# A change to a kernel

A Trainium2 kernel in Tile for eight cores. Each change is traced through the code before it is run; then its result is given, and at the end why.

## The inputs

From the reference program:

~~~python
D_MODEL = 1024
BATCH = 1
SEQ = 1024
DEPTH = 1
N_META = 16
GRID_W = 64
EXPAND = 2
D_MIX = EXPAND * D_MODEL
GLA_WIDTH = D_MIX // 2
GLA_HEADS = 4
GLA_DV = GLA_WIDTH // GLA_HEADS
GLA_DK = GLA_DV // 2
GLA_KEY_WIDTH = GLA_HEADS * GLA_DK
GLA_GATE_RANK = 16
GLA_TAU = 16.0
GLA_CHUNK = 64
NA_WIDTH = D_MIX - GLA_WIDTH
NA_HEAD_DIM = 64
NA_HEADS = NA_WIDTH // NA_HEAD_DIM
NA_WIN_H_MAX = 8
NA_WIN_W = 16
RMS_EPS = 1e-6
IN_SPLIT_WIDTHS = (GLA_KEY_WIDTH, GLA_KEY_WIDTH, GLA_WIDTH, GLA_GATE_RANK, GLA_GATE_RANK, GLA_WIDTH,
                   NA_WIDTH, NA_WIDTH, NA_WIDTH, NA_WIDTH)
D_IN_PROJ = sum(IN_SPLIT_WIDTHS)
kernel_name = "hybrid_gla_natten_meta_encoder"
_drawn_inputs = setup_float32
def setup_float32(seed: int = 0) -> dict:
    key = jax.random.key(0)
    ks = jax.random.split(key, 16)
    f32 = jnp.float32
    nrm = lambda k, s, sc: jax.random.normal(k, s, f32) * sc
    return {
        "x": nrm(ks[0], (BATCH, SEQ, D_MODEL), 1.0),
        "meta_tokens": nrm(ks[1], (N_META, D_MODEL), 1.0),
        "norm_g": 1.0 + nrm(ks[2], (DEPTH, D_MODEL), 0.02),
        "w_in": nrm(ks[3], (DEPTH, D_MODEL, D_IN_PROJ), D_MODEL ** -0.5),
        "w_decay_fwd": nrm(ks[4], (DEPTH, GLA_GATE_RANK, GLA_KEY_WIDTH), GLA_GATE_RANK ** -0.5),
        "b_decay_fwd": nrm(ks[5], (DEPTH, GLA_KEY_WIDTH), 0.1),
        "w_decay_bwd": nrm(ks[6], (DEPTH, GLA_GATE_RANK, GLA_KEY_WIDTH), GLA_GATE_RANK ** -0.5),
        "b_decay_bwd": nrm(ks[7], (DEPTH, GLA_KEY_WIDTH), 0.1),
        "gla_out_norm_g": 1.0 + nrm(ks[8], (DEPTH, GLA_DV), 0.02),
        "q_norm_g": 1.0 + nrm(ks[9], (DEPTH, NA_HEAD_DIM), 0.02),
        "k_norm_g": 1.0 + nrm(ks[10], (DEPTH, NA_HEAD_DIM), 0.02),
        "rpb": nrm(ks[11], (DEPTH, NA_HEADS, 2 * NA_WIN_H_MAX - 1, 2 * NA_WIN_W - 1), 0.02),
        "meta_bias": nrm(ks[12], (DEPTH, NA_HEADS, N_META), 0.02),
        "w_out": nrm(ks[13], (DEPTH, D_MIX, D_MODEL), D_MIX ** -0.5),
    }
def setup_float32(seed=0):
    import zlib
    import numpy as np
    out = dict(_drawn_inputs(seed))
    spreads = {}
    factors = {'norm_g': 3.417,
     'b_decay_fwd': 4.758,
     'b_decay_bwd': 4.898,
     'gla_out_norm_g': 7.612,
     'q_norm_g': 8.0,
     'k_norm_g': 8.0,
     'rpb': 8.0,
     'meta_bias': 8.0}
    for name, (base, spread) in spreads.items():
        noise = np.random.default_rng([zlib.crc32(name.encode()), seed]).standard_normal(out[name].shape)
        drawn = base * np.exp(spread * noise) if base else spread * noise
        out[name] = __import__('jax').numpy.asarray(drawn.astype(out[name].dtype))
    for name, factor in factors.items():
        out[name] = (out[name] * factor).astype(out[name].dtype)
    return out
def setup_inputs():
    return {k: jnp.asarray(v).astype(jnp.bfloat16) for k, v in setup_float32(0).items()}
~~~

## The kernel

This version passes the check below.

~~~python
from contextlib import ExitStack
import ml_dtypes
import numpy as np
import concourse.bass as bass
import concourse.tile as tile
from concourse import mybir
from concourse.libnrt import PhysicalAddress, get_dma_mask_from_physical, logical_to_physical_core_id
from concourse.masks import make_identity
BF = mybir.dt.bfloat16
F32 = mybir.dt.float32
U16 = mybir.dt.uint16
ACT = mybir.ActivationFunctionType
OP = mybir.AluOpType
AX = mybir.AxisListType
NEG = -1.0e30
GROUP = [list(range(8))]
C8 = ("core_a", "core_b", "hbm")
C4 = ("core_a", "core_b")
def input_shard_spec():
    return {
        "w_decay_fwd": (None, None, C4),
        "b_decay_fwd": (None, C4),
        "w_decay_bwd": (None, None, C4),
        "b_decay_bwd": (None, C4),
        "gla_out_norm_g": (None, "hbm"),
        "rpb": (None, C8, None, None),
        "meta_bias": (None, C8, None),
    }
def _na_masks():
    out = np.zeros((2, 3, 128, 440), np.float32)
    for cb in range(2):
        for v, (q0, k0, nr) in enumerate(((0, 0, 8), (4, 0, 11), (12, 8, 8))):
            for qr in range(4):
                r = q0 + qr
                rs = min(max(r - 4, 0), 8)
                for qc in range(32):
                    c = cb * 32 + qc
                    cs = min(max(c - 8, 0), 48)
                    m = np.full((nr, 40), NEG, np.float32)
                    for i in range(nr):
                        if rs <= k0 + i < rs + 8:
                            lo = cs - cb * 24
                            m[i, lo:lo + 16] = 0.0
                    out[cb, v, qr * 32 + 31 - qc, :nr * 40] = m.reshape(-1)
    return out
def _consts():
    blk = np.zeros((128, 128), np.float32)
    blk[:64, :64] = 1.0 / 64
    blk[64:, 64:] = 1.0 / 64
    mf = np.zeros((128, 128), np.float32)
    mb = np.zeros((128, 128), np.float32)
    for j in range(128):
        for i in range(128):
            if i // 64 == j // 64:
                mf[j, i] = float(i >= j)
                mb[j, i] = float(i <= j)
    flip = np.zeros((128, 128), np.float32)
    for q in range(128):
        flip[q // 32 * 32 + 31 - q % 32, q] = 1.0
    rep = np.zeros((128, 128), np.float32)
    for p in range(128):
        rep[p % 32, p] = 1.0
    early = np.concatenate([blk, mf, mb, mf, mb, flip, rep], axis=1)
    return early, _na_masks().transpose(2, 0, 1, 3).reshape(128, -1)
def _rev(ap):
    (p, (st, n)) = ap.ap
    return bass.AP(ap.tensor, ap.offset + (n - 1) * st, [list(p), [-st, n]])
def kernel(tc, ins, outs):
    nc = tc.nc
    V, S, G, T = nc.vector, nc.scalar, nc.gpsimd, nc.tensor
    pid = nc.sync.partition_id()
    x, win, wout = ins["x"][0], ins["w_in"][0], ins["w_out"][0]
    c_early, c_masks = _consts()
    d_early = nc.inline_tensor(c_early.astype(ml_dtypes.bfloat16), name="cearly")
    d_masks = nc.inline_tensor(c_masks.astype(ml_dtypes.bfloat16), name="cmasks")
    d_pad = nc.dram_tensor("rpbpad", [30, 96], BF)
    d_v3 = nc.dram_tensor("v3", [2, 16, 40, 128], BF)
    with tc.sbuf_pool(name="c", bufs=1) as cp, tc.sbuf_pool(name="x", bufs=1) as xp, tc.sbuf_pool(name="r", bufs=2) as rp, ExitStack() as banks:
        S.preload_act_table_set("natural_log_exp_and_others")
        pp = banks.enter_context(tc.psum_pool(name="ps1", bufs=2, reuse_waits="tile"))
        def bank(tag, bufs):
            return lambda: pp.tile([128, 512], F32, name=tag, tag=tag, bufs=bufs)
        mm, yt, acct, tpb = bank("mm", 2), bank("y", 2), bank("u", 2), bank("tp", 2)
        def tpt():
            return tpb()[:].bitcast(BF)
        warm = cp.tile([128, 128], BF, name="warm")
        V.memset(warm[:], 0.0)
        wps = yt()
        for i in range(36):
            T.matmul(wps[:, 0:128], warm[:], warm[:], start=True, stop=True)
        ident = cp.tile([128, 128], BF, name="ident")
        make_identity(nc, ident[:])
        ones = cp.tile([128, 128], BF, name="ones")
        G.memset(ones[:], 1.0)
        mhalf = cp.tile([128, 4], F32, name="mhalf")
        G.memset(mhalf[:], -0.5)
        eps = cp.tile([128, 1], F32, name="eps")
        G.memset(eps[:], 1e-6)
        one = cp.tile([128, 1], F32, name="one")
        G.memset(one[:], 1.0)
        xm = cp.tile([16, 1024], BF, name="xm")
        xt = [xp.tile([128, 1024], BF, name=f"x{t}", offset=2048 * t) for t in range(8)]
        ngB = cp.tile([128, 1024], BF, name="ngB")
        uT = [cp.tile([128, 8, 512], BF, name=f"uT{c}") for c in range(2)]
        uTm = cp.tile([128, 8, 16], BF, name="uTm")
        cearly = cp.tile([128, 7 * 128], BF, name="cearly_s")
        def load_x(t):
            nc.sync.dma_start(out=xt[t][:], in_=x[t * 128:(t + 1) * 128, :])
        W = {}
        def load_w(name, off, n):
            w = cp.tile([128, 8, n], BF, name="w_" + name)
            nc.sync.dma_start(out=w[:], in_=win[:, bass.ds(off, n) if not isinstance(off, int) else slice(off, off + n)].rearrange("(k p) n -> p k n", p=128))
            W[name] = w
        hd = (pid // 2) * 128
        wv = cp.tile([128, 8, 256], BF, name="w_v")
        W["v"] = wv
        def load_v(i, off):
            nc.sync.dma_start(out=wv[:, :, i * 128:(i + 1) * 128], in_=win[:, bass.ds(pid * 128 + off, 128)].rearrange("(k p) n -> p k n", p=128))
        load_x(0)
        nc.sync.dma_start(out=ngB[:], in_=ins["norm_g"][0].unsqueeze(0).to_broadcast([128, 1024]))
        load_x(1)
        load_v(0, 1024)
        load_x(2)
        nc.sync.dma_start(out=xm[:], in_=ins["meta_tokens"][:, :])
        load_v(1, 5152)
        load_x(3)
        load_w("r", 2048, 32)
        load_x(4)
        wd2 = cp.tile([32, 256], BF, name="wd2")
        G.memset(wd2[:], 0.0)
        nc.sync.dma_start(out=wd2[0:16, 0:128], in_=ins["w_decay_fwd"][0])
        nc.sync.dma_start(out=wd2[16:32, 128:256], in_=ins["w_decay_bwd"][0])
        col = cp.tile([128, 6], BF, name="col")
        nc.sync.dma_start(out=col[:, 2:3], in_=ins["b_decay_fwd"][0].unsqueeze(1))
        nc.sync.dma_start(out=col[:, 3:4], in_=ins["b_decay_bwd"][0].unsqueeze(1))
        load_x(5)
        nc.sync.dma_start(out=cearly[:], in_=d_early[:, :])
        load_x(6)
        load_x(7)
        load_w("gk", hd + 512, 128)
        load_w("gq", hd + 0, 128)
        load_w("nk", pid * 128 + 4128, 128)
        load_w("nq", pid * 128 + 3104, 128)
        for i, (nm) in enumerate(("q_norm_g", "k_norm_g")):
            for hh in range(2):
                nc.sync.dma_start(out=col[64 * hh:64 * hh + 64, i:i + 1], in_=ins[nm][0].unsqueeze(1))
        nc.sync.dma_start(out=col[:, 4:5], in_=ins["gla_out_norm_g"][0].unsqueeze(1))
        colf = cp.tile([128, 8], F32, name="colf")
        V.tensor_scalar(colf[:, 2:4], col[:, 2:4], -1.0, None, OP.mult)
        V.tensor_copy(colf[:, 4:5], col[:, 4:5])
        V.tensor_copy(colf[:, 1:2], col[:, 1:2])
        V.tensor_scalar(colf[:, 0:1], col[:, 0:1], 0.125, None, OP.mult)
        wd = cp.tile([128, 2, 128], BF, name="wd")
        rpb_s = cp.tile([30, 96], BF, name="rpb_s")
        G.memset(rpb_s[:], 0.0)
        nc.sync.dma_start(out=rpb_s[:, 32:63], in_=ins["rpb"][0].rearrange("h d j -> (h d) j"))
        nc.sync.dma_start(out=d_pad[:, :], in_=rpb_s[:])
        masks = xp.tile([128, 2, 3, 440], BF, name="masks", offset=0)
        nc.sync.dma_start(out=masks[:].rearrange("p a b c -> p (a b c)"), in_=d_masks[:, :])
        Ub = [[cp.tile([128, 12, 40], BF, name=f"U{h}{cb}") for cb in range(2)] for h in range(2)]
        for h in range(2):
            for cb in range(2):
                for qr in range(4):
                    src = bass.AP(d_pad[:, :].tensor, h * 1440 + (3 - qr) * 96 + 16 - 8 * cb, [[1, 32], [96, 12], [1, 40]])
                    nc.sync.dma_start(out=Ub[h][cb][32 * qr:32 * qr + 32, :, :], in_=src)
        mbt = cp.tile([128, 2, 16], BF, name="mbt")
        nc.sync.dma_start(out=mbt[:].rearrange("p h m -> p (h m)"), in_=ins["meta_bias"][0].rearrange("h m -> (h m)").unsqueeze(0).to_broadcast([128, 32]))
        load_w("ng", pid * 128 + 6176, 128)
        load_w("gg", pid * 128 + 2080, 128)
        wo = cp.tile([128, 16, 1024], BF, name="wo")
        xres = cp.tile([128, 1024], BF, name="xres")
        m01 = cp.tile([128, 512], BF, name="m01")
        G.memset(m01[:], 1.0)
        G.memset(m01[:].rearrange("p (c i) -> p c i", i=64)[:, :, 0:1], 0.0)
        blk = cearly[:, 0:128]
        gmask = cearly[:, 128:640]
        def norm_x(xin, P, alt):
            ss = rp.tile([128, 1], F32, name="ss", bufs=4)
            junk = rp.tile([128, 1024], BF, name="junk", bufs=1)
            S.activation(junk[:P], xin[:], ACT.Square, scale=1.0 / 32, accum_out=ss[:P])
            rs = rp.tile([128, 1], F32, name="rs", bufs=4)
            S.activation(ss[:P], ss[:P], ACT.Ln, bias=eps[:P])
            S.activation(rs[:P], ss[:P], ACT.Exp, scale=-0.5)
            xs = rp.tile([128, 1024], BF, name="xs", bufs=3)
            if alt:
                xg = rp.tile([128, 1024], BF, name="xg", bufs=2)
                G.tensor_tensor(xg[:P], xin[:], ngB[:P], OP.mult)
                V.tensor_scalar(xs[:P], xg[:P], rs[:P], None, OP.mult)
            else:
                V.scalar_tensor_tensor(xs[:P], xin[:], rs[:P], ngB[:P], OP.mult, OP.mult)
            return xs
        def transpose_x(xs, P, outT):
            tp = tpt()
            for k in range(8):
                T.transpose(tp[:, k * 128:k * 128 + P], xs[:P, k * 128:(k + 1) * 128], ident[:P, :P])
            V.tensor_copy(outT, tp[:].rearrange("p (k n) -> p k n", k=8)[:, :, 0:P])
        def fm(name, c):
            ps = mm()
            n = 16 if c == 2 else 512
            u = uTm if c == 2 else uT[c]
            for k in range(8):
                T.matmul(ps[:, :n], W[name][:, k, :], u[:, k, :], start=k == 0, stop=k == 7)
            return ps, n
        knT = [cp.tile([128, n], BF, name=f"kn{i}") for i, n in enumerate((512, 512, 16))]
        qnT = [cp.tile([128, 512], BF, name=f"qn{i}") for i in range(2)]
        def qk_norm(pre, name, c, gcol, out):
            ps, n = pre
            sq = rp.tile([128, 512], BF, name="sq")
            S.activation(sq[:, :n], ps[:, :n], ACT.Square)
            ss = yt()
            T.matmul(ss[:, :n], blk, sq[:, :n], start=True, stop=True)
            l = rp.tile([128, 512], F32, name="gs")
            S.activation(l[:, :n], ss[:, :n], ACT.Ln, bias=eps[:])
            rr = rp.tile([128, 512], F32, name="rr")
            S.activation(rr[:, :n], l[:, :n], ACT.Exp, scale=-0.5)
            if name == "nq":
                for b in range(2):
                    pv = lambda a: a[:, 256 * b:256 * (b + 1)].rearrange("p (r cb c) -> p r cb c", r=4, cb=2)
                    for cb in range(2):
                        V.scalar_tensor_tensor(out[:, 256 * b + 128 * cb:256 * b + 128 * (cb + 1)].rearrange("p (r c) -> p r c", r=4), pv(ps)[:, :, cb, :], gcol, pv(rr)[:, :, cb, :], OP.mult, OP.mult)
            else:
                V.scalar_tensor_tensor(out[:], ps[:, :n], gcol, rr[:, :n], OP.mult, OP.mult)
        gqT = [cp.tile([128, 512], BF, name=f"gq{i}") for i in range(2)]
        gkT = [cp.tile([128, n], BF, name=f"gk{i}") for i, n in enumerate((512, 512, 16))]
        qin = [[cp.tile([128, 512], BF, name=f"qin{d}{i}") for i in range(2)] for d in range(2)]
        kin = [[cp.tile([128, n], BF, name=f"kin{d}{i}") for i, n in enumerate((512, 512, 16))] for d in range(2)]
        kst = [[cp.tile([128, n], BF, name=f"kst{d}{i}") for i, n in enumerate((512, 512, 16))] for d in range(2)]
        adec = [[cp.tile([128, n], F32, name=f"a{d}{i}") for i, n in enumerate((8, 8, 1))] for d in range(2)]
        decays = {}
        def decay_gates(c):
            n = 16 if c == 2 else 512
            u = uTm if c == 2 else uT[c]
            ps = mm()
            for k in range(8):
                j = k % 4
                T.matmul(ps[32 * j:32 * j + 32, :n], W["r"][:, k, :], u[:, k, :], start=k < 4, stop=k >= 4, tile_position=(0, 32 * j))
            rT = rp.tile([128, 512], BF, name="rT")
            S.activation(rT[:, :n], ps[:, :n], ACT.Copy)
            dirs = range(1 if c == 2 else 2)
            y, yc = {}, {}
            decays[c] = y, yc
            for d in dirs:
                y[d] = yt()
                T.matmul(y[d][:, :n], wd[:, d, :], rT[:, :n], start=True, stop=True)
                yc[d] = rp.tile([128, 512], F32, name="yc")
                V.tensor_scalar(yc[d][:, :n], y[d][:, :n], colf[:, 2 + d:3 + d], 40.0, OP.add, OP.min)
                S.activation(yc[d][:, :n], yc[d][:, :n], ACT.Exp)
                S.activation(yc[d][:, :n], yc[d][:, :n], ACT.Ln, bias=one[:])
        def decay_sums(c):
            n = 16 if c == 2 else 512
            y, yc = decays[c]
            for d in range(1 if c == 2 else 2):
                V.scalar_tensor_tensor(yc[d][:, :n], y[d][:, :n], colf[:, 2 + d:3 + d], yc[d][:, :n], OP.add, OP.max)
                gs = rp.tile([128, 512], F32, name="gs")
                if d == 0:
                    V.tensor_tensor_scan(gs[:, :n], m01[:, :n], yc[d][:, :n], 0.0, OP.mult, OP.add)
                else:
                    V.tensor_tensor_scan(_rev(gs[:, :n]), m01[:, :n], _rev(yc[d][:, :n]), 0.0, OP.mult, OP.add)
                decays[d, c] = gs
        def decay_apply(c):
            n = 16 if c == 2 else 512
            for d in range(1 if c == 2 else 2):
                gs = decays[d, c]
                if c == 2:
                    last = gs[:, 15:16]
                else:
                    last = gs[:].rearrange("p (c i) -> p c i", i=64)[:, :, 0 if d else 63]
                S.activation(adec[d][c][:], last, ACT.Exp, scale=-1.0 / 16)
                ei = rp.tile([128, 512], BF, name="ei")
                S.activation(ei[:, :n], gs[:, :n], ACT.Exp, scale=1.0 / 16)
                V.tensor_tensor(kin[d][c][:], gkT[c][:], ei[:, :n], OP.mult)
                if c == 2:
                    V.tensor_scalar(kst[d][c][:], kin[d][c][:], adec[d][c][:], None, OP.mult)
                else:
                    G.tensor_tensor(kst[d][c][:].rearrange("p (c i) -> p c i", i=64), kin[d][c][:].rearrange("p (c i) -> p c i", i=64), adec[d][c][:].unsqueeze(2).to_broadcast([128, 8, 64]), OP.mult)
                if c < 2:
                    e = rp.tile([128, 512], BF, name="e")
                    S.activation(e[:], gs[:], ACT.Exp, scale=-1.0 / 16)
                    V.tensor_tensor(qin[d][c][:], gqT[c][:], e[:], OP.mult)
        def gproj(c):
            ps, n = fm("gk", c)
            S.activation(gkT[c][:], ps[:, :n], ACT.Copy)
            if c < 2:
                ps, n = fm("gq", c)
                S.activation(gqT[c][:], ps[:, :n], ACT.Copy, scale=128 ** -0.5)
        vall = cp.tile([128, 8, 256], BF, name="vall")
        vm = cp.tile([16, 256], BF, name="vm")
        def vproj(t2):
            ps = mm()
            for i in range(2):
                t = 2 * t2 + i
                for k in range(8):
                    T.matmul(ps[:, i * 256:(i + 1) * 256], uT[t // 4][:, k, (t % 4) * 128:(t % 4 + 1) * 128], wv[:, k, :], start=k == 0, stop=k == 7)
            S.activation(vall[:, 2 * t2:2 * t2 + 2, :].rearrange("p a n -> p (a n)"), ps[:], ACT.Copy, scale=0.5)
        E = mybir.EngineType
        with tc.manual_schedule(engines={E.Activation, E.DVE}):
            xs = {0: norm_x(xt[0], 128, 0)}
            for t in range(9):
                if t < 4:
                    for i in range(8):
                        T.matmul(wps[:, 0:128], xt[t][:, 0:128], xt[t][:, 128:256], start=True, stop=True)
                if t < 7:
                    xs[t + 1] = norm_x(xt[t + 1], 128, (t + 1) % 2)
                elif t == 7:
                    xs[8] = norm_x(xm, 16, 0)
                if t < 8:
                    transpose_x(xs[t], 128, uT[t // 4][:, :, (t % 4) * 128:(t % 4 + 1) * 128])
                else:
                    transpose_x(xs[8], 16, uTm[:, :, :])
                if t in (3, 5):
                    vproj((t - 3) // 2)
                if t == 7:
                    decay_gates(0)
                if t == 5:
                    wdp = mm()
                    T.matmul(wdp[:, 0:256], cearly[0:32, 768:896], wd2[:], start=True, stop=True)
                    V.tensor_scalar(wd[:].rearrange("p d n -> p (d n)"), wdp[:, 0:256], -1.0, None, OP.mult)
        AT = [cp.tile([128, 2, 2, 128], BF, name=f"AT{i}") for i in range(4)]
        for a in AT:
            G.memset(a[:], 0.0)
        kTok = [cp.tile([128, 4, 2, 128], BF, name=f"kTok{c}") for c in range(2)]
        kTm = cp.tile([16, 128], BF, name="kTm")
        St = [[cp.tile([128, 128], BF, name=f"S{d}_{c}") for c in range(16)] for d in range(2)]
        def meta_values():
            ps = mm()
            for i in range(2):
                for k in range(8):
                    T.matmul(ps[:, i * 16:(i + 1) * 16], wv[:, k, i * 128:(i + 1) * 128], uTm[:, k, :], start=k == 0, stop=k == 7)
            vmT = rp.tile([128, 32], BF, name="vmT", bufs=1)
            S.copy(vmT[:], ps[:, 0:32])
            tp = tpt()
            for i in range(2):
                T.transpose(tp[:16, i * 128:(i + 1) * 128], vmT[:, i * 16:(i + 1) * 16], ident[:])
            S.activation(vm[:], tp[:16, 0:256], ACT.Copy, scale=0.5)
        def meta_state():
            tp = tpt()
            T.transpose(tp[:16, 0:128], kst[0][2][:], ident[:])
            V.tensor_copy(kTm[:], tp[:16, 0:128])
            um = acct()
            T.matmul(um[:, 0:128], kTm[:], vm[:, 0:128], start=True, stop=True)
            V.tensor_copy(St[0][0][:], um[:, 0:128])
        def token_major_keys(c):
            tp = tpt()
            for t in range(4):
                for d in range(2):
                    T.transpose(tp[:, (t * 2 + d) * 128:(t * 2 + d + 1) * 128], kst[d][c][:, t * 128:(t + 1) * 128], ident[:])
            S.copy(kTok[c][:].rearrange("p t d n -> p (t d n)"), tp[:])
        def intra(t2):
            ps = acct()
            for i in range(2):
                t = t2 * 2 + i
                sl = slice((t % 4) * 128, (t % 4 + 1) * 128)
                for d in range(2):
                    T.matmul(ps[:, (i * 2 + d) * 128:(i * 2 + d + 1) * 128], kin[d][t // 4][:, sl], qin[d][t // 4][:, sl], start=True, stop=True)
            V.copy_predicated(AT[t2][:].rearrange("p t d n -> p (t d n)"), gmask.bitcast(U16), ps[:])
        def updates(d, c):
            us = [acct(), acct()]
            for i in range(4):
                for p in range(2):
                    T.matmul(us[p][:, i * 128:(i + 1) * 128], kTok[c][64 * p:64 * p + 64, i, d, :], vall[64 * p:64 * p + 64, 4 * c + i, 0:128], start=True, stop=True)
            return us
        def state(d, c, us):
            if c == (0 if d else 15):
                return
            uu = us[c % 2][:, (c % 8 // 2) * 128:(c % 8 // 2 + 1) * 128]
            if d and c == 15:
                V.tensor_copy(St[1][14][:], uu)
            else:
                V.scalar_tensor_tensor(St[d][c - 1 if d else c + 1][:], St[d][c][:], adec[d][c // 8][:, c % 8:c % 8 + 1], uu, OP.mult, OP.add)
        def states(d, c):
            us = updates(d, c)
            for j in range(8):
                state(d, 8 * c + (7 - j if d else j), us)
        decay_sums(0)
        gproj(0)
        decay_apply(0)
        decay_gates(1)
        decay_sums(1)
        gproj(1)
        decay_apply(1)
        meta_values()
        gproj(2)
        decay_gates(2)
        decay_sums(2)
        decay_apply(2)
        token_major_keys(0)
        vproj(2)
        vproj(3)
        meta_state()
        states(0, 0)
        intra(0)
        intra(1)
        token_major_keys(1)
        states(1, 1)
        intra(2)
        intra(3)
        states(0, 1)
        V2 = cp.tile([128, 2, 12, 128], BF, name="V2")
        G.memset(V2[0:32, :, 8:12, :], 0.0)
        for cb in range(2):
            for par in range(2):
                nc.sync.dma_start(
                    out=d_v3[cb].rearrange("(t q) c f -> q c t f", q=2)[par],
                    in_=vall[64 * par + 24 * cb:64 * par + 24 * cb + 40, :, 128:256])
        v3f = [d_v3[cb].rearrange("r c f -> (r c) f") for cb in range(2)]
        for cb in range(2):
            for s0, r0, cnt in ((0, 0, 3), (3, 4, 3), (6, 8, 2)):
                nc.sync.dma_start(out=V2[0:120, cb, s0:s0 + cnt, :], in_=v3f[cb][r0 * 40:(r0 + 3 * cnt) * 40, :].rearrange("(g p) f -> p g f", p=120))
            for s0, r0 in ((8, 6), (9, 9), (10, 13), (11, 14)):
                nc.sync.dma_start(out=V2[24:104, cb, s0, :], in_=v3f[cb][r0 * 40:(r0 + 2) * 40, :])
            for s0 in range(8, 12):
                nc.sync.dma_start(out=V2[104:120, cb, s0, :], in_=vm[:, 128:256])
        SLOTS = ((0, 1, 8), (0, 1, 2, 9), (3, 4, 5, 10), (6, 7, 11))
        for i in range(4):
            nc.sync.dma_start(out=wo[:, 4 * i:4 * i + 4, :], in_=wout[512 * i:512 * (i + 1), :].rearrange("(k p) n -> p k n", p=128))
        nc.sync.dma_start(out=xres[:], in_=x[bass.ds(pid * 128, 128), :])
        qk = [("nk", 0), ("nq", 0), ("nk", 1), ("nq", 1), ("nk", 2)]
        pre = fm(*qk[0])
        for i, (nm, c) in enumerate(qk):
            cur = pre
            pre = fm(*qk[i + 1]) if i < 4 else None
            qk_norm(cur, nm, c, colf[:, 1:2] if nm == "nk" else colf[:, 0:1], knT[c] if nm == "nk" else qnT[c])
        def silu(ps, out):
            th = rp.tile([128, 512], BF, name="ei")
            S.activation(th[:], ps, ACT.Tanh, scale=0.5)
            V.scalar_tensor_tensor(out, th[:], 1.0, ps, OP.add, OP.mult)
        gates = {(nm, c): cp.tile([128, 512], BF, name=f"s{nm}{c}") for nm in ("gg", "ng") for c in range(2)}
        for nm in ("gg", "ng"):
            for c in range(2):
                ps, _ = fm(nm, c)
                S.copy(gates[nm, c][:], ps[:])
        states(1, 0)
        for nm in ("gg", "ng"):
            for c in range(2):
                silu(gates[nm, c][:], gates[nm, c][:])
        B = {}
        for v, (nr, k0) in enumerate(((8, 4), (11, 0), (8, 0))):
            for cb in range(2):
                for h in range(2):
                    b = cp.tile([128, nr * 40 + 16], BF, name=f"B{v}{cb}{h}")
                    G.tensor_tensor(b[:, :nr * 40], Ub[h][cb][:, k0:k0 + nr, :].rearrange("p r c -> p (r c)"), masks[:, cb, v, :nr * 40], OP.add)
                    G.tensor_copy(b[:, nr * 40:], mbt[:, h, :])
                    B[v, cb, h] = b
        banks.close()
        pp = banks.enter_context(tc.psum_pool(name="ps3", bufs=2, reuse_waits="tile"))
        spt, mm, acct, tpb = bank("sp", 3), bank("g", 2), bank("ob", 1), bank("tp", 2)
        sendg = cp.tile([128, 8, 130], BF, name="sendg")
        gotg = cp.tile([128, 8, 130], BF, name="gotg")
        sendn = cp.tile([128, 8, 128], BF, name="sendn")
        gotn = cp.tile([128, 8, 128], BF, name="gotn")
        def gla_out(c):
            gs = gates["gg", c]
            o = mm()
            for i in range(4):
                t = c * 4 + i
                for d in range(2):
                    T.matmul(o[:, i * 128:(i + 1) * 128], vall[:, t, 0:128], AT[t // 2][:, t % 2, d, :], start=d == 0, stop=False, skip_group_check=True)
                for p in range(2):
                    ch = 2 * t + p
                    sl = slice((i * 2 + p) * 64, (i * 2 + p + 1) * 64)
                    T.matmul(o[:, sl], St[0][ch][:], qin[0][c][:, sl], start=False, stop=ch == 15, skip_group_check=True)
                    if ch < 15:
                        T.matmul(o[:, sl], St[1][ch][:], qin[1][c][:, sl], start=False, stop=True, skip_group_check=True)
            sq = rp.tile([128, 512], BF, name="sq")
            S.activation(sq[:], o[:], ACT.Square)
            V.scalar_tensor_tensor(sendg[:, 4 * c:4 * c + 4, 0:128], o[:].rearrange("p (t n) -> p t n", t=4), colf[:, 4:5], gs[:].rearrange("p (t n) -> p t n", t=4), OP.mult, OP.mult)
            ssp = mm()
            for i in range(4):
                T.matmul(ssp[:, i:i + 1], sq[:, i * 128:(i + 1) * 128], ones[:, 0:1], start=True, stop=True)
            V.tensor_copy(sendg[:, 4 * c:4 * c + 4, 128], ssp[:, 0:4])
            V.tensor_tensor(sendg[:, 4 * c:4 * c + 4, 129], ssp[:, 0:4], sendg[:, 4 * c:4 * c + 4, 128], OP.subtract)
        def kap(h, r0, nr, cb):
            out = []
            r = r0
            while r < r0 + nr:
                c = r // 8
                n = min(r0 + nr, 8 * c + 8) - r
                out.append((r - r0, n, knT[c][64 * h:64 * h + 64, :].rearrange("p (r w) -> p r w", w=64)[:, r - 8 * c:r - 8 * c + n, 24 * cb:24 * cb + 40]))
                r += n
            return out
        BLK = ((0, 8, 0), (0, 11, 1), (4, 11, 1), (8, 8, 2))
        blk_state = {}
        item_P = {}
        def na_scores(b, x4):
            cb, h = x4 // 2, x4 % 2
            k0, nr, v = BLK[b]
            n = nr * 40
            if x4 == 0:
                blk_state[b] = (rp.tile([128, 4], F32, name="sm", bufs=2), acct())
            q = qnT[b // 2][64 * h:64 * h + 64, (b % 2 * 2 + cb) * 128:(b % 2 * 2 + cb + 1) * 128]
            sp = spt()
            T.matmul(sp[:, :n + 16], cearly[:, 640:768], B[v, cb, h][:], start=True, stop=False, skip_group_check=True)
            for off, cnt, ka in kap(h, k0, nr, cb):
                T.matmul(sp[:, off * 40:(off + cnt) * 40], q, ka, start=False, stop=False, skip_group_check=True)
            T.matmul(sp[:, n:n + 16], q, knT[2][64 * h:64 * h + 64, :], start=False, stop=True, skip_group_check=True)
            nm = rp.tile([128, 1], F32, name="nm", bufs=4)
            V.tensor_reduce(nm[:], sp[:, :n + 16], AX.X, OP.max, negate=True)
            P = rp.tile([128, 456], BF, name="P", bufs=4)
            S.activation(P[:, :n + 16], sp[:, :n + 16], ACT.Exp, bias=nm[:], accum_out=blk_state[b][0][:, x4:x4 + 1])
            item_P[b, x4] = P
        def na_values(b, x4):
            cb, h = x4 // 2, x4 % 2
            n = BLK[b][1] * 40
            slots = SLOTS[b]
            g = len(slots)
            P = item_P[b, x4]
            sm, ob = blk_state[b]
            tp = tpt()
            for i in range(g):
                c0 = 120 * i if i < g - 1 else n + 16 - 120
                T.transpose(tp[:120, i * 128:(i + 1) * 128], P[:, c0:c0 + 120], ident[:])
            PT = rp.tile([128, 4, 128], BF, name="PT", bufs=4)
            (S.copy if x4 % 2 else V.tensor_copy)(PT[:120, :g, :].rearrange("p g n -> p (g n)"), tp[:120, :g * 128])
            for i, sl in enumerate(slots):
                T.matmul(ob[:, x4 * 64:(x4 + 1) * 64], PT[:120, i, :], V2[:120, cb, sl, h * 64:(h + 1) * 64], start=i == 0, stop=i == g - 1)
            if x4 < 3:
                return
            tpo = ob[:, 256:384].bitcast(BF)
            rc = rp.tile([128, 4], F32, name="rc", bufs=2)
            V.reciprocal(rc[:], sm[:])
            og = rp.tile([128, 256], BF, name="og")
            V.tensor_tensor(og[:].rearrange("p (h n) -> p h n", h=4), ob[:, 0:256].rearrange("p (h n) -> p h n", h=4), rc[:].unsqueeze(2).to_broadcast([128, 4, 64]), OP.mult)
            for cb in range(2):
                T.transpose(tpo[:, cb * 128:(cb + 1) * 128], og[:, cb * 128:(cb + 1) * 128], ident[:])
            dst = sendn[:, 2 * b:2 * b + 2, :].rearrange("p a n -> p (a n)").rearrange("p (r cb c) -> p cb r c", r=4, cb=2)
            gv = gates["ng", b // 2][:, (b % 2) * 256:(b % 2) * 256 + 256].rearrange("p (r cb c) -> p cb r c", r=4, cb=2)
            V.tensor_tensor(dst, tpo[:, 0:256].rearrange("p (cb r c) -> p cb r c", cb=2, r=4), gv, OP.mult)
        gla_out(0)
        gla_out(1)
        with tc.collective(replica_groups=GROUP, shared_outs=[gotg[:]], sems=1) as cc:
            inc = cc.remote_dma_broadcast_einops(gotg[:], sendg[:], remote_sem=cc.sems[0], rearrange="R p S f -> S p R f")
            cc.wait_inc(cc.sems[0], inc, acquire=[gotg[:]])
        items = [(b, x4) for b in range(4) for x4 in range(4)]
        na_scores(*items[0])
        na_scores(*items[1])
        for i in range(16):
            if i + 2 < 16:
                na_scores(*items[i + 2])
            na_values(*items[i])
        sh = rp.tile([128, 4], F32, name="sh", bufs=1)
        V.tensor_reduce(sh[:], gotg[:].rearrange("p (h e) n -> p h e n", e=2)[:, :, :, 128:130], AX.XY, OP.add)
        V.tensor_scalar(sh[:], sh[:], 4.0 / 256, 1e-6, OP.mult, OP.add)
        rh = rp.tile([128, 4], F32, name="rh", bufs=1)
        G.tensor_tensor(rh[:], sh[:], mhalf[:], OP.pow)
        dg = rp.tile([128, 4, 128], BF, name="e")
        for h in range(4):
            V.tensor_scalar(dg[:, h, :], ident[:], rh[:, h:h + 1], None, OP.mult)
        R = mm()
        T.matmul(R[:], ones[:], dg[:].rearrange("p h n -> p (h n)"), start=True, stop=True)
        gn = rp.tile([128, 4, 2, 128], BF, name="xs", bufs=3)
        V.tensor_tensor(gn[:], gotg[:].rearrange("p (h e) n -> p h e n", e=2)[:, :, :, 0:128], R[:].rearrange("p (h n) -> p h n", h=4).unsqueeze(2).to_broadcast([128, 4, 2, 128]), OP.mult)
        with tc.collective(replica_groups=GROUP, shared_outs=[gotn[:]], sems=1) as cc:
            inc = cc.remote_dma_broadcast_einops(gotn[:], sendn[:], remote_sem=cc.sems[0], rearrange="R p S f -> S p R f")
            cc.wait_inc(cc.sems[0], inc, acquire=[gotn[:]])
        NQ = 4
        qw = 1024 // NQ
        allr = [xp.tile([128, 8, qw], BF, name=f"allr{i}", offset=16 * qw * i) for i in range(NQ)]
        res = [cp.tile([128, qw], BF, name=f"res{i}") for i in range(NQ)]
        accs = [mm(), mm()]
        for nh in range(2):
            cs = slice(nh * 512, (nh + 1) * 512)
            for k in range(8):
                T.matmul(accs[nh][:], gn[:, k // 2, k % 2, :], wo[:, k, cs], start=k == 0, stop=False, skip_group_check=True)
        for q in range(NQ):
            cs = slice(q * qw, (q + 1) * qw)
            a = accs[q // 2][:, (q % 2) * qw:(q % 2 + 1) * qw]
            for r in range(8):
                T.matmul(a, gotn[:, r, :], wo[:, 8 + r, cs], start=False, stop=r == 7, skip_group_check=True)
            V.tensor_tensor(res[q][:], a, xres[:, cs], OP.add)
        dst = outs[0][0].rearrange("(r p) f -> p r f", p=128)
        with tc.collective(replica_groups=GROUP, shared_outs=[a[:] for a in allr], sems=NQ) as cc:
            for arm in tc.SwitchCoreId([E.Pool, E.SP], n=128):
                rank = arm.logical % 8
                phys = [logical_to_physical_core_id(arm.logical - rank + r, arm.node_id_4, trn_type="TRN2") for r in range(8)]
                masks = [get_dma_mask_from_physical(phys[r], phys[0]) for r in range(8)]
                to = PhysicalAddress.from_phys(phys[0], node_id=arm.node_id_4)
                if rank == 0:
                    cc.wait_entry_barrier(synchronizes=[a[:] for a in allr])
                for q in range(NQ):
                    cs = slice(q * qw, (q + 1) * qw)
                    if rank == 0:
                        cc.wait_inc(cc.sems[q], sum(m.bit_count() for m in masks[1:]), acquire=[allr[q][:]])
                        nc.sync.dma_start(out=dst[:, 0, cs], in_=res[q][:])
                        nc.sync.dma_start(out=dst[:, 1:8, cs], in_=allr[q][:, 1:8, :])
                    else:
                        cc.remote_dma(allr[q][:, rank, :], res[q][:], remote_sem=cc.sems[q], pid=to.pnc, routing_id=to.rid, dma_engine_mask=masks[rank])
~~~

## The check

Each version is built for the chip and then run in the instruction-level simulator with its race detector on. The run must end, and the outputs must be finite and agree with the reference within bounds. A version can fail by a data race, a semaphore race, a deadlock, NaN or inf, wrong values, a read of memory that it has not written, or a refusal by the build. The simulator fills memory that was never written with NaN and refuses most reads of bytes that still belong to an earlier tile. Tile gives a tile its slot at its first write; tiles of one tag take their slots in the order in which the code first writes them, while other ready work may be reordered; a deadlock over slots is found when the kernel is built.

## Change 1, to the kernel above

~~~diff
--- before.py
+++ after.py
@@ -194,8 +194,8 @@
             for k in range(8):
                 T.transpose(tp[:, k * 128:k * 128 + P], xs[:P, k * 128:(k + 1) * 128], ident[:P, :P])
             V.tensor_copy(outT, tp[:].rearrange("p (k n) -> p k n", k=8)[:, :, 0:P])
-        def fm(name, c):
-            ps = mm()
+        def fm(name, c, new=None):
+            ps = (new or mm)()
             n = 16 if c == 2 else 512
             u = uTm if c == 2 else uT[c]
             for k in range(8):
@@ -427,7 +427,7 @@
         gates = {(nm, c): cp.tile([128, 512], BF, name=f"s{nm}{c}") for nm in ("gg", "ng") for c in range(2)}
         for nm in ("gg", "ng"):
             for c in range(2):
-                ps, _ = fm(nm, c)
+                ps, _ = fm(nm, c, tpb)
                 S.copy(gates[nm, c][:], ps[:])
         states(1, 0)
         for nm in ("gg", "ng"):
@@ -533,22 +533,29 @@
         items = [(b, x4) for b in range(4) for x4 in range(4)]
         na_scores(*items[0])
         na_scores(*items[1])
-        for i in range(16):
-            if i + 2 < 16:
-                na_scores(*items[i + 2])
+        for i in range(8):
+            na_scores(*items[i + 2])
             na_values(*items[i])
-        sh = rp.tile([128, 4], F32, name="sh", bufs=1)
-        V.tensor_reduce(sh[:], gotg[:].rearrange("p (h e) n -> p h e n", e=2)[:, :, :, 128:130], AX.XY, OP.add)
-        V.tensor_scalar(sh[:], sh[:], 4.0 / 256, 1e-6, OP.mult, OP.add)
-        rh = rp.tile([128, 4], F32, name="rh", bufs=1)
-        G.tensor_tensor(rh[:], sh[:], mhalf[:], OP.pow)
-        dg = rp.tile([128, 4, 128], BF, name="e")
-        for h in range(4):
-            V.tensor_scalar(dg[:, h, :], ident[:], rh[:, h:h + 1], None, OP.mult)
-        R = mm()
-        T.matmul(R[:], ones[:], dg[:].rearrange("p h n -> p (h n)"), start=True, stop=True)
-        gn = rp.tile([128, 4, 2, 128], BF, name="xs", bufs=3)
-        V.tensor_tensor(gn[:], gotg[:].rearrange("p (h e) n -> p h e n", e=2)[:, :, :, 0:128], R[:].rearrange("p (h n) -> p h n", h=4).unsqueeze(2).to_broadcast([128, 4, 2, 128]), OP.mult)
+        with tc.manual_schedule(engines={E.DVE}):
+            for i in range(8, 16):
+                if i + 2 < 16:
+                    na_scores(*items[i + 2])
+                na_values(*items[i])
+                if i == 11:
+                    sh = rp.tile([128, 4], F32, name="sh", bufs=1)
+                    V.tensor_reduce(sh[:], gotg[:].rearrange("p (h e) n -> p h e n", e=2)[:, :, :, 128:130], AX.XY, OP.add)
+                    V.tensor_scalar(sh[:], sh[:], 4.0 / 256, 1e-6, OP.mult, OP.add)
+                    rh = rp.tile([128, 4], F32, name="rh", bufs=1)
+                    G.tensor_tensor(rh[:], sh[:], mhalf[:], OP.pow)
+                if i == 12:
+                    dg = rp.tile([128, 4, 128], BF, name="e")
+                    for h in range(4):
+                        V.tensor_scalar(dg[:, h, :], ident[:], rh[:, h:h + 1], None, OP.mult)
+                    R = mm()
+                    T.matmul(R[:], ones[:], dg[:].rearrange("p h n -> p (h n)"), start=True, stop=True)
+                if i == 13:
+                    gn = rp.tile([128, 4, 2, 128], BF, name="xs", bufs=3)
+                    V.tensor_tensor(gn[:], gotg[:].rearrange("p (h e) n -> p h e n", e=2)[:, :, :, 0:128], R[:].rearrange("p (h n) -> p h n", h=4).unsqueeze(2).to_broadcast([128, 4, 2, 128]), OP.mult)
         with tc.collective(replica_groups=GROUP, shared_outs=[gotn[:]], sems=1) as cc:
             inc = cc.remote_dma_broadcast_einops(gotn[:], sendn[:], remote_sem=cc.sems[0], rearrange="R p S f -> S p R f")
             cc.wait_inc(cc.sems[0], inc, acquire=[gotn[:]])
~~~

### Trace

**Step 1. Hunks in order.**
(a) `fm(name, c, new=None)` takes its bank from `(new or mm)()`. This touches the PSUM tags `mm` and `tp` of pool `ps1`.
(b) The four gate projections call `fm(nm, c, tpb)`, so their tiles move from tag `mm` to tag `tp`.
(c) The sixteen-trip loop splits into trips 0 to 7 and trips 8 to 15. The second part sits under `tc.manual_schedule(engines={E.DVE})`. The `sh`/`rh` work moves to i = 11, `dg`/`R` to i = 12 and `gn` to i = 13. This touches tags `sh`, `rh`, `e`, `xs`, PSUM tag `g`, and the read of `gotg`.

**Step 2. Which bank maker does `fm` see?**
`tpb` is passed while `pp` is still `ps1`. `banks.close()` and the new assignment `spt, mm, acct, tpb = ...` come after the gate loop. So `tpb()` gives a [128, 512] F32 tile of `ps1`, 2 KiB per partition, one bank. A lambda is truthy, so `new or mm` picks it. The calls `fm("gk", c)`, `fm("gq", c)` and `fm(*qk[i])` pass no third argument and still get `mm`. Pool `ps1` holds 2 + 2 + 2 + 2 = 8 banks before and after, because the tag already existed with that shape.

**Step 3. Do the gate matmuls start clean in a `tp` bank?**
Earlier `tp` tiles held bf16 transposes through `tpb()[:].bitcast(BF)`, so stale bits and data could be there. The first matmul of each gate has `start=k == 0` and covers `ps[:, :512]`, the whole bank on 128 partitions. The Trainium skill's PSUM page says such a first matmul clears the bank's bits and overwrites. All 512 columns are therefore written before `S.copy(gates[nm, c][:], ps[:])` reads them. ScalarE may read PSUM in fp32, so the operand is legal.

**Step 4. Slots of `tp` in `ps1`.**
The last users before the gates are `meta_values`, `token_major_keys(0)`, `meta_state` and `token_major_keys(1)`, each ending in one copy out. Then come gates gg0, gg1, ng0, ng1.
- gg0 needs a slot; the tile two earlier is `meta_state`'s, whose reader is `V.tensor_copy(kTm[:], ...)`.
- For gg1 it is `token_major_keys(1)`'s, whose reader is `S.copy`.
- For ng0 it is gg0's, read by `S.copy`, and for ng1 gg1's.

None of these readers depends on a later gate. `states(1, 0)` uses only tag `u`. No cycle forms here, and program order satisfies each handover.

**Step 5. Handover to `ps3`.**
Does the next pool take a bank still read by a gate copy? The pool is opened with `reuse_waits="tile"`, and each gate tile has its accessors recorded: eight matmuls and one `S.copy`. Whichever `ps3` tile lands there must wait on those accesses, as it already had to for the transposes. The tiles are ordinary tracked tiles, so nothing in this hunk bypasses the tracking.

**Step 6. Loop indices.**
The prologue scores items 0 and 1. Trips i = 0..7 score items 2..9 and take values 0..7; items[9] exists, so dropping the guard is harmless. Trips 8..13 score items 10..15; trips 14 and 15 fail `i + 2 < 16`. Values 8..15 are all taken. Each item is scored once, then valued once, as before. `for h in range(4)` sets an outer `h`, but `na_scores` and `na_values` assign their own `h`, so nothing captured changes.

**Step 7. Are the moved reads preceded by their writers?**
`sh` reads `gotg` columns 128:130. Both `gla_out` calls fill `sendg`, and the first collective with `cc.wait_inc(cc.sems[0], inc, acquire=[gotg[:]])` is emitted before the loop. So the acquire still precedes the read in the code and orders it. `rh` needs `mhalf`, memset at the top. `dg` needs `ident` and `rh` from i = 11. `R` needs `ones` and `dg` from i = 12. `gn` at i = 13 needs `R` and `gotg`. The final projection still finds `gn` defined before its matmuls.

**Step 8. Can a fixed DVE order block itself?**
Vector order runs as follows.
- i = 8: max-reduce of item 10, then PT copy of 8.
- i = 11: reduce of 13; then values 11 end block 2 with `reciprocal`, `og` and the `dst` multiply; then the two `sh` operations.
- i = 12: reduce of 14, PT copy of 12, four `dg` scalings.
- i = 13: reduce of 15; PT of 13 is on ScalarE; then `gn`.
- i = 14: PT copy of 14.
- i = 15: closing operations of block 3.

The `sh` reduce stalls Vector until `gotg` arrives. Does any core's send of `sendg` need Vector work after that? `sendg` comes from `gla_out`, which uses no attention result. Every core runs the same program, so each core's send of `sendg` is independent of its own stalled Vector queue. The second collective needs `sendn`, but its wait comes later in the code and `rh` on Pool does not depend on it. Pool's `pow` waits for `sh` alone, and `dg` waits for `pow`. The chain Vector to Pool to Vector to PE to Vector always runs forward.

**Step 9. Slots under that order.**
- `sp` has 3: item 13 needs `exp` of 10, which needs only the reduce of 10 and a P slot.
- `P` has 4: item 13 needs the transposes of item 9, done at i = 9. Item 15 needs those of 11.
- `nm` has 4: the reduce of 14 needs `exp` of 10.
- `ps3`'s `tp` has 2: item 12 needs the PT copy of 10 on Vector, and 13 needs the copy of 11 on ScalarE.
- `PT` has 4: item 14 needs item 10's value matmuls.
- `ob` has 1: block 3's tile is asked for at i = 10, but is first written by the value matmuls of i = 12, after block 2's `dst` multiply at i = 11.
- `sm` has 2: block 3's needs block 1's `reciprocal`, at i = 7.

Each release depends only on Vector work that stands earlier in the code than the instruction that needs it.

**Step 10. Tag `g` and the SBUF tags.**
First writes in `ps3` run o0, ssp0, o1, ssp1, R, accs[0], accs[1], in the same sequence as before. `R` reuses o1's slot, whose last readers are in `gla_out(1)`. accs[1] then needs `R` released by `gn`, and `gn` needs neither accumulator. Tags `e`, `xs`, `sh` and `rh` keep their sizes, and no later use of them is crossed, so space does not grow.

**Step 11. Values and operands.**
The moved statements are textually the same; `gn` takes one PSUM input, `R`. `G.tensor_tensor` touches only SBUF. `E` is defined before the first manual block, which already mixes manual and automatic engines.

**Step 12. Weighing.**
No race, cycle or unwritten read has appeared. The riskiest new access is the `gotg` reduce placed in the middle of a fixed Vector order. It is closed by the earlier `acquire=[gotg[:]]` and by `sendg` not depending on the attention loop. The remaining doubt is how manual order behaves against slot allocation inside the builder. The forecast is a pass.

Verdict before the run: it passes the check (chance of passing: 88 in 100).

### Result

The version passed the check.

## Why change 1 passed

A near version read memory that it had not written, or went out of bounds:

~~~text
concourse.bass_interp.WorkerFailure: Worker process crashed during simulation: 1 (exit code 1), 2 (exit code 1), 3 (exit code 1), 5 (exit code 1), 6 (exit code 1), 7 (exit code 1), 8 (exit code 1)
Worker 1 raised RuntimeError: Attempt to read data for sbuf tensor sendn_1146 (id: 218) accessed memory that's uninitialized
(The other workers' errors are in this exception's `raised`, and on stderr.)
~~~

From that version to this one:

~~~diff
--- before.py
+++ after.py
@@ -542,5 +542,5 @@
                     na_scores(*items[i + 2])
                 na_values(*items[i])
-                if i == 12:
+                if i == 11:
                     sh = rp.tile([128, 4], F32, name="sh", bufs=1)
                     V.tensor_reduce(sh[:], gotg[:].rearrange("p (h e) n -> p h e n", e=2)[:, :, :, 128:130], AX.XY, OP.add)
@@ -548,4 +548,5 @@
                     rh = rp.tile([128, 4], F32, name="rh", bufs=1)
                     G.tensor_tensor(rh[:], sh[:], mhalf[:], OP.pow)
+                if i == 12:
                     dg = rp.tile([128, 4, 128], BF, name="e")
                     for h in range(4):
@@ -553,9 +554,10 @@
                     R = mm()
                     T.matmul(R[:], ones[:], dg[:].rearrange("p h n -> p (h n)"), start=True, stop=True)
+                if i == 13:
                     gn = rp.tile([128, 4, 2, 128], BF, name="xs", bufs=3)
                     V.tensor_tensor(gn[:], gotg[:].rearrange("p (h e) n -> p h e n", e=2)[:, :, :, 0:128], R[:].rearrange("p (h n) -> p h n", h=4).unsqueeze(2).to_broadcast([128, 4, 2, 128]), OP.mult)
-                    with tc.collective(replica_groups=GROUP, shared_outs=[gotn[:]], sems=1) as cc:
-                        inc = cc.remote_dma_broadcast_einops(gotn[:], sendn[:], remote_sem=cc.sems[0], rearrange="R p S f -> S p R f")
-                        cc.wait_inc(cc.sems[0], inc, acquire=[gotn[:]])
+        with tc.collective(replica_groups=GROUP, shared_outs=[gotn[:]], sems=1) as cc:
+            inc = cc.remote_dma_broadcast_einops(gotn[:], sendn[:], remote_sem=cc.sems[0], rearrange="R p S f -> S p R f")
+            cc.wait_inc(cc.sems[0], inc, acquire=[gotn[:]])
         NQ = 4
         qw = 1024 // NQ
~~~

The place where the near version broke is the second broadcast, which reads all of `sendn` and is its only reader. `na_values` writes `sendn[:, 2 * b:2 * b + 2, :]` only on `x4 == 3`, so slots 0-1, 2-3, 4-5 and 6-7 are filled at trips 3, 7, 11 and 15.

In the near version everything from `sh` to `cc.wait_inc(cc.sems[0], inc, acquire=[gotn[:]])` stood under `if i == 12:`. The broadcast of `sendn[:]` was therefore traced three trips before slots 6 and 7 were written. No earlier write of those two slots existed for the dependency tracking to order it behind, and worker 1 reported `sendn_1146` as uninitialized. The message names the tensor, not the slots; slots 6 and 7 follow from the code.

Here the `with tc.collective(...)` for `gotn` stands at kernel level after trip 15, as it did before the change, so all eight slots have writers ahead of the send. Only work independent of `sendn` moved into the loop: `sh`, `rh`, `dg`, `R` and `gn` read `gotg`, whose acquire is traced before the loop, and constants.

The rule comes from the code and the message: a read is ordered only behind writes traced before it, and here the simulator refused bytes never written.

On a chip. No chip run of this version is shown, and a pass in the simulator leaves that open.

The trace in hindsight. The forecast was right. Steps 7 and 8 decided it: the `gotg` acquire precedes the moved reads, and `sendg` does not depend on the attention loop, so a stalled Vector queue delays no core's send of `sendg`. Step 9's slot counts recompute correctly, as does step 10's sequence for tag `g`. The gap is `sendn`: step 6 notes "Values 8..15 are all taken", but no step ties trip 15's write of slots 6 and 7 to a broadcast placed after the loop, and step 12 ranks the `gotg` read instead. Step 12 left open how manual order meets slot allocation; the pass settles this for this build.

To carry over. When tail work is pulled into a loop that fills a send buffer piece by piece, find the trip that writes the last piece and check that the whole-buffer send is still traced after it.
